# A change to a kernel

A Trainium2 kernel in raw Bass. Each change is traced through the code before it is run; then its result is given, and at the end why.

## The inputs

From the reference program:

~~~python
D_MODEL = 1024
BATCH = 1
SEQ = 2048
DEPTH = 1
DEC_BATCH = 1
DEC_SEQ = 64
PAST_LEN = 512
CHUNK = 64
QBLOCK = 128
HEAD_DIM = 64
N_HEADS = (D_MODEL // 2) // HEAD_DIM
N_KV_HEADS = 2
IDX_HEADS = 8
IDX_DIM = 32
TOPK_MAX = 256
MEM_TOKENS = 256
MEM_HEADS = 4
MEM_WIDTH = MEM_HEADS * HEAD_DIM
POOL_WIDTH = D_MODEL // 4
POOL_GROUPS = 4
POOL_WINDOWS = (2, 4, 8, 16)
POOL_HIST = 15
ATTN_WIDTH = N_HEADS * HEAD_DIM
MIX_WIDTH = POOL_WIDTH + ATTN_WIDTH + MEM_WIDTH
D_FF = 2816
CONV_W = 3
ROPE_THETA = 500000.0
ROT_DIM = HEAD_DIM // 4
IDX_ROT_DIM = IDX_DIM // 4
EPS = 1e-6
SPLITS = (POOL_WIDTH, N_HEADS * HEAD_DIM, N_KV_HEADS * HEAD_DIM, N_KV_HEADS * HEAD_DIM,
          IDX_HEADS * IDX_DIM, IDX_DIM, IDX_HEADS, MEM_WIDTH)
IN_WIDTH = sum(SPLITS)
kernel_name = "hybrid_pool_dsa_memory_streaming_step"
~~~

The reference program's inputs, by name, type and shape:

~~~text
x_prompt: float32 [1, 2048, 1024]
x_sample: float32 [1, 64, 1024]
mem_prompt: float32 [1, 256, 1024]
cache_k: float32 [1, 1, 512, 2, 64]
cache_v: float32 [1, 1, 512, 2, 64]
cache_kidx: float32 [1, 1, 512, 32]
cache_mem_k: float32 [1, 1, 256, 4, 64]
cache_mem_v: float32 [1, 1, 256, 4, 64]
state_pool: float32 [1, 1, 15, 256]
state_ffn_conv: float32 [1, 1, 2, 5632]
norm1: float32 [1, 1024]
w_in: float32 [1, 1024, 1576]
q_norm: float32 [1, 64]
k_norm: float32 [1, 64]
pool_w: float32 [1, 4, 64, 64]
pool_scale: float32 [1, 256]
mem_norm: float32 [1, 1024]
w_mem_k: float32 [1, 1024, 256]
w_mem_v: float32 [1, 1024, 256]
mem_q_norm: float32 [1, 64]
mem_k_norm: float32 [1, 64]
w_out: float32 [1, 1024, 1024]
norm2: float32 [1, 1024]
w_up: float32 [1, 1024, 5632]
conv_w: float32 [1, 3, 5632]
conv_b: float32 [1, 5632]
w_down: float32 [1, 2816, 1024]
~~~

## The kernel

This version passes the check below. Parts that the changes do not touch are left out, as marked.

~~~python
import math
import numpy as np
from contextlib import ExitStack
import concourse.bass as bass
import concourse.mybir as mybir
from concourse.alu_op_type import AluOpType as ALU
F32, F32R, I32 = mybir.dt.float32, mybir.dt.float32r, mybir.dt.int32
ACT = mybir.ActivationFunctionType
AX = mybir.AxisListType
P = 128
D, SEQ, TS, PAST = 1024, 2048, 64, 512
ROWS = SEQ + TS
KC = D // P
NB = SEQ // P
HD, NH, NKV = 64, 8, 2
GQ = NH // NKV
IH, ID = 8, 32
MT, MH = 256, 4
PW, PG, HIST = 256, 4, 15
WINDOWS = (2, 4, 8, 16)
FF = 2816
FT = FF // P
CHUNK = 64
EPS = 1e-6
U0, Q0, K0, V0, QI0, KI0, WI0, QM0, INW = 0, 256, 768, 896, 1024, 1280, 1312, 1320, 1576
RAW = 3
GROUPS = ((0, 512), (512, 1024), (1024, 1320), (1320, 1576))
LS = PAST + TS
TOPK_P, TOPK_S = min(256, SEQ // 4), min(256, LS // 4)
SLOT_Q, SLOT_QI, SLOT_QM, SLOT_K, SLOT_KI = 0, 8, 16, 20, 22
NSLOT = 23
# ... lines 32 to 35 left out
RING = 3
# ... lines 37 to 40 left out
    def __init__(self, eng, sem, done=0):
        self.eng, self.sem, self.done = eng, sem, done
    def step(self, instruction):
        instruction.then_inc(self.sem, 1)
        self.done = self.done + 1
        self.eng.wait_ge(self.sem, self.done)
RSQRT_SEED = 1597463007.0
def rsqrt(dve, st, r, v, t, signal=None):
    st.step(dve.tensor_scalar(r.bitcast(I32), v.bitcast(I32), -0.5, RSQRT_SEED, ALU.mult, ALU.add))
    for i in range(4):
        st.step(dve.tensor_tensor(t, r, r, ALU.mult))
        st.step(dve.scalar_tensor_tensor(t, t, -0.5, v, ALU.mult, ALU.mult))
        last = dve.scalar_tensor_tensor(r, t, 1.5, r, ALU.add, ALU.mult)
# ... lines 54 to 61 left out
class Pool_:
    def __init__(self, nc, ctx, tag):
        self.nc, self.ctx, self.tag = nc, ctx, tag
    def sb(self, name, shape, dt=F32):
        return self.ctx.enter_context(self.nc.sbuf_tensor(f"{self.tag}_{name}", shape, dt))
    def ps(self, name, shape, dt=F32):
        return self.ctx.enter_context(self.nc.psum_tensor(f"{self.tag}_{name}", shape, dt))
    def sem(self, name):
        return self.ctx.enter_context(self.nc.semaphore(f"{self.tag}_{name}"))
# ... lines 71 to 73 left out
        def _(pool):
            used = sorted(nc.released_uncleared_semaphores)
            assert used == list(range(used[0], used[-1] + 1))
            pool.sem_clear(range(used[0], used[-1] + 1))
def phase_memory(nc, t, keep):
    with ExitStack() as ctx:
        m = Pool_(nc, ctx, "mem")
        mem = m.sb("mem", [P, 2, D])
        wraw = m.sb("wraw", [P, KC, 512])
        whi, wlo = m.sb("whi", [P, KC, 512], F32R), m.sb("wlo", [P, KC, 512], F32R)
        gain = m.sb("gain", [P, KC])
# ... lines 85 to 88 left out
        junk = m.sb("junk", [P, D])
        ss, rs, tmp = m.sb("ss", [P, 2]), m.sb("rs", [P, 2]), m.sb("tmp", [P, 8])
        ssh, rsh = m.sb("ssh", [P, 8]), m.sb("rsh", [P, 8])
        xhi, xlo = m.sb("xhi", [P, KC, P], F32R), m.sb("xlo", [P, KC, P], F32R)
# ... lines 93 to 98 stand in the diff
        dve_steps, pool_steps, stored = m.sem("dve"), m.sem("pool"), m.sem("stored")
        ident = keep["ident"]
        LOADS = 11
        block = ctx.enter_context(nc.Block())
        @block.sync
        def _(sp):
# ... lines 105 to 117 left out
            for dst, src in loads:
                sp.dma_start(dst, src, allow_slow_non_contiguous=len(dst.shape) == 2).then_inc(loaded, 16)
# ... lines 120 to 126 stand in the diff
                    dst = t[name].rearrange("l b (m p) h d -> (l b m) p (h d)", p=P)[i]
                    sp.dma_start(dst, kv[:, i, 256 * n:256 * n + 256]).then_inc(stored, 16)
            sp.wait_ge(stored, 64)
        @block.gpsimd
        def _(pool):
            pool.memset(ident[:, :], 0.0).then_inc(pool_steps, 1)
            pool.wait_ge(pool_steps, 1)
            pool.affine_select(out=ident[:, :], in_=ident[:, :], compare_op=ALU.not_equal, fill=1.0, base=0,
                               pattern=[[-1, P]], channel_multiplier=1).then_inc(ident_ready, 1)
        @block.scalar
        def _(act):
            act.wait_ge(loaded, 16 * LOADS)
            for i in range(2):
                act.activation(junk[:, :], mem[:, i, :], ACT.Square, accum_out=ss[:, i:i + 1]).then_inc(squares, 1)
                act.wait_ge(squares, i + 1)
            for c in range(KC):
                act.activation(whi[:, c, :], wraw[:, c, :], ACT.Identity, scale=gain[:, c:c + 1]).then_inc(w_hi, 1)
            for i in range(2):
                act.wait_ge(xt, i + 1)
                if i:
                    act.wait_ge(product, i)
                for h in range(2):
                    ins = act.activation(xhi[:, 4 * h:4 * h + 4, :], ps_x[:, 512 * h:512 * h + 512].rearrange("p (c n) -> p c n", n=P), ACT.Copy)
                ins.then_inc(x_hi, 1)
        @block.tensor
        def _(pe):
            pe.wait_ge(ident_ready, 1)
            pe.wait_ge(loaded, 16 * LOADS)
            for i in range(2):
                if i:
                    pe.wait_ge(x_lo, i)
                for c in range(KC):
                    ins = pe.transpose(ps_x[:, P * c:P * c + P], mem[:, i, P * c:P * c + P], ident[:, :])
                ins.then_inc(xt, 1)
                pe.wait_ge(x_lo, i + 1)
                pe.wait_ge(w_lo, KC)
                for c in range(KC):
                    for n, (a, b) in enumerate(((xhi, whi), (xhi, wlo), (xlo, whi))):
                        ins = pe.matmul(ps_kv[:, i, :], a[:, c, :], b[:, c, :], start=(c == 0 and n == 0), stop=(c == KC - 1 and n == 2))
                ins.then_inc(product, 1)
            for g in range(7):
                pe.wait_ge(stacked, (1, 2, 3, 4, 5, 5, 6)[g])
                if g >= 2:
                    pe.wait_ge(kept, g - 1)
# ... lines 171 to 176 stand in the diff
            dve.wait_ge(squares, 2)
            st.step(dve.tensor_scalar(ss[:, :], ss[:, :], 1.0 / D, EPS, ALU.mult, ALU.add))
            rsqrt(dve, st, rs[:, :], ss[:, :], tmp[:, 0:2])
            for c in range(KC):
                dve.wait_ge(w_hi, c + 1)
                dve.scalar_tensor_tensor(wlo[:, c, :], wraw[:, c, :], gain[:, c:c + 1], whi[:, c, :].bitcast(F32),
                                         ALU.mult, ALU.subtract).then_inc(w_lo, 1)
# ... lines 184 to 206 left out
            for g in range(7):
                dve.wait_ge(turned, g + 1)
                src = ps_t[:, g % 2, :].rearrange("p (s n) -> p s n", n=P)
                if g < 4:
                    ins = dve.tensor_copy(keep["mkT"][:, g // 2, :, P * (g % 2):P * (g % 2) + P], src)
# ... lines 212 to 214 left out
                        ins = dve.tensor_copy(dst, ps_t[:, g % 2, :].rearrange("p (c h n) -> p h c n", h=NKV, n=P)[:, j])
# ... lines 216 to 221 stand in the diff
    last = dve.tensor_tensor(out[:, :, n:2 * n], x, out[:, :, 0:n].bitcast(F32), ALU.subtract)
    if signal is not None:
        last.then_inc(signal, 1)
def split_index(dve, st, out, x, key, signal=None):
    hi, lo = ((0, 2), (1, 3)) if key else ((0, 1), (2, 3))
    part = lambda n: out[:, :, ID * n:ID * n + ID]
    for n in hi:
        first = dve.tensor_copy(part(n), x)
    st.step(first)
    for n in lo:
# ... lines 232 to 237 stand in the diff
    with ExitStack() as ctx:
        m = Pool_(nc, ctx, "proj")
        wraw, w_loaded = keep["w_in"], keep["w_in_loaded"]
# ... lines 241 to 259 stand in the diff
        consts, gain_loaded = m.sem("consts"), m.sem("gain_loaded")
        w_hi, w_lo = m.sem("w_hi"), m.sem("w_lo")
# ... lines 262 to 265 left out
        heads_ready, turned, read_act = m.sem("heads_ready"), m.sem("turned"), m.sem("read_act")
        stored = [m.sem("stored0"), m.sem("stored1")]
        cleared, turned_stored, dve_steps, old_ready, pool_out = m.sem("cleared"), m.sem("turned_stored"), m.sem("dve"), m.sem("old_ready"), m.sem("pool_out")
        ident = keep["ident"]
# ... lines 270 to 315 left out
        block = ctx.enter_context(nc.Block())
        @block.sync
        def _(sp):
            def load_rows(n, u, T):
                sp.dma_start(x[0:T, u, :], xrows("x_prompt", "x_sample", "b (n p) d -> (b n) p d", n, T)).then_inc(x_loaded[u], 16)
            def load_rope(n, u, T):
                if T == P:
                    src = t["rope_table"][0:SEQ].rearrange("(n p) w -> n p w", p=P)[bass.ds(n, 1)].rearrange("n p w -> p (n w)")
                else:
                    src = t["rope_table"][PAST:LS]
# ... lines 326 to 334 stand in the diff
                (band0[:, :, :], t["band_first"].rearrange("g p n -> p g n")),
                (band_old[96:P, :, :], t["band_old"].rearrange("g p n -> p g n")),
                (u_old_s[P - HIST:P, :], t["state_pool"].rearrange("l b r w -> (l b r) w")),
# ... lines 338 to 340 left out
            ):
                sp.dma_start(dst, src, allow_slow_non_contiguous=len(dst.shape) == 2).then_inc(consts, 16)
# ... lines 343 to 362 left out
            def store_turned(n, u, T, i):
                sp.wait_ge(read_act, N_T * (n + 1))
                sp.dma_start(t["sT"][bass.ds(n, 1)].rearrange("n p (s w) -> p (n s) w", w=P)[:, :, 0:T], sT[:, :, 0:T].bitcast(F32)).then_inc(turned_stored, 16)
                at = bass.ds(n * P, P) if T == P else slice(SEQ, ROWS)
# ... lines 367 to 369 left out
                if isinstance(n, int) and n >= NB - 1:
                    name = "new_pool_prompt" if T == P else "new_pool_sample"
                    sp.dma_start(t[name].rearrange("l b r w -> (l b r) w"), pr[T - HIST:T, u, U0:Q0]).then_inc(pool_out, 16)
# ... lines 373 to 375 left out
            sp.wait_ge(stored[0], 16 * STORES * (NB // 2 + 1))
            sp.wait_ge(stored[1], 16 * STORES * (NB // 2))
            sp.wait_ge(turned_stored, 32 * (NB + 1))
            sp.wait_ge(pool_out, 32)
        @block.gpsimd
        def _(pool):
            pool.memset(pool_w[:, :, :], 0.0).then_inc(cleared, 1)
            pool.memset(u_old_s[:, :], 0.0).then_inc(cleared, 1)
        @block.scalar
        def _(act):
# ... lines 386 to 393 stand in the diff
                    ins = act.activation(xhi[:, 4 * h:4 * h + 4, 0:T], ps_x[:, 512 * h:512 * h + 512].rearrange("p (c n) -> p c n", n=P)[:, :, 0:T], ACT.Copy)
                ins.then_inc(x_hi, 1)
            def square(n, u, T, i):
                act.wait_ge(x_loaded[u], 16 * (i + 1))
                act.wait_ge(squares, n)
                act.activation(junk[0:T, :], x[0:T, u, :], ACT.Square, accum_out=ss[0:T, u:u + 1]).then_inc(squares, 1)
            def first_square(n, u, T, i):
                if isinstance(n, int) and n == 0:
# ... lines 402 to 407 stand in the diff
                    act.wait_ge(old_ready, n)
                for g, (a, b) in enumerate(GROUPS):
                    if g == 1 and not (isinstance(n, int) and n == NB):
                        square(n + 1, 1 - u, TS if isinstance(n, int) and n + 1 == NB else P, i + u)
                    if g == 3 and not (isinstance(n, int) and n == 0):
                        place_heads(n - 1, P)
                    act.wait_ge(product, 4 * n + g + 1)
                    act.activation(pr[0:T, u, a:b], ps_g[0:T, g, 0:b - a], ACT.Identity, scale=rs[0:T, u:u + 1]).then_inc(product_read, 1)
            def place_heads(n, T):
                act.wait_ge(turned_stored, 32 * n)
                for g in range(6):
                    k = min(4, NSLOT - 4 * g)
                    act.wait_ge(turned, N_T * n + g + 1)
                    src = ps_t[:, g % 2, :].rearrange("p (s n) -> p s n", n=P)[:, 0:k, 0:T]
                    act.activation(sT[:, 4 * g:4 * g + k, 0:T], src, ACT.Copy).then_inc(read_act, 1)
# ... lines 423 to 435 left out
        def _(pe):
# ... lines 437 to 465 left out
            def mix_pool(n, u, T, i):
# ... lines 467 to 471 left out
                first = isinstance(n, int) and n == 0
# ... lines 473 to 477 left out
                ins.then_inc(turned, 1)
# ... lines 479 to 481 left out
                ins.then_inc(turned, 1)
            pipeline(main=product_of, turn=turn, finish=mix_pool, loop=pe.Fori)
        @block.vector
        def _(dve):
            st = Steps(dve, dve_steps)
            st.step(dve.memset(u_old[:, :], 0.0))
            dve.memset(tmp[:, :], 0.0).then_inc(old_ready, 1)
# ... lines 489 to 495 stand in the diff
                st.step(dve.tensor_scalar(hgain[:, 10, :], hgain[:, 10, :], HD ** -0.5, None, ALU.mult))
# ... lines 497 to 508 left out
            def rotate(x1, x2, both, cos, sin, w):
# ... lines 510 to 514 left out
                last = dve.tensor_tensor(both, a, b, ALU.add)
# ... lines 516 to 553 left out
class Rows:
    def __init__(self, n):
# ... lines 556 to 560 left out
        self.keep = TOPK_S if self.sample else (TOPK_P if self.S > TOPK_P else 0)
        self.groups = [self.tiles[a:a + 4] for a in range(0, len(self.tiles), 4)]
        self.units = [self.segs[a:a + 2] for a in range(0, len(self.segs), 2)]
        self.at = SEQ if self.sample else P * n
BLOCKS = [Rows(n) for n in range(NB + 1)]
def phase_attend(nc, t, keep):
    with ExitStack() as ctx:
# ... lines 568 to 578 stand in the diff
        firsts, idle = m.sb("firsts", [P, 2, 9]), m.sb("idle", [P, 1])
        top, beyond = firsts[:, 0, 0:8], firsts[:, 1, :]
# ... lines 581 to 583 left out
        wanted = m.sb("wanted", [P, 8])
        ps_i, ps_l = m.ps("ps_i", [P, 512]), m.ps("ps_l", [P, 4, 512])
# ... lines 586 to 598 stand in the diff
        qi_loaded, index_keys_loaded = [m.sem("qi_loaded0"), m.sem("qi_loaded1")], m.sem("index_keys_loaded")
        tables_loaded, first_keys = m.sem("tables_loaded"), m.sem("first_keys")
        raw_scores, relu_ready, paired = m.sem("raw_scores"), m.sem("relu_ready"), m.sem("paired")
        seg_kept, scores_taken, pool_steps = m.sem("seg_kept"), m.sem("scores_taken"), m.sem("pool")
        logits, masked, exp_done = m.sem("logits"), m.sem("masked"), m.sem("exp_done")
        turned, copied, pv_done, rows_ready = m.sem("turned"), [m.sem("copied0"), m.sem("copied1")], m.sem("pv_done"), m.sem("rows_ready")
        stored, dve_steps, tie_steps, general_steps = m.sem("stored"), m.sem("dve"), m.sem("ties"), m.sem("general")
        ident = keep["ident"]
# ... lines 607 to 610 left out
        segs_before, units_before, groups_before = [0], [0], [0]
# ... lines 612 to 650 left out
        def copy_groups(act, b, h, between=None, exponentials=None):
            count = len(b.groups) if h < NH else 2
            for g in range(count):
# ... lines 654 to 676 left out
                for w, dst, src in pieces:
                    src = src.rearrange("p (s n) -> p s n", n=P)[:, :, 0:b.T]
# ... lines 679 to 684 left out
        block = ctx.enter_context(nc.Block())
        @block.sync
        def _(sp):
            sT = t["sT"].rearrange("n p (s w) -> s p n w", w=P)
# ... lines 689 to 698 left out
            def load_index(n):
# ... lines 700 to 704 left out
                src = t["sT"][n].rearrange("p (s w) -> p s w", w=P)
                sp.dma_start(qi[:, u, :, 0:b.T].bitcast(F32), src[:, SLOT_QI:SLOT_QI + IH, 0:b.T]).then_inc(qi_loaded[u], 16)
            def load(b):
# ... lines 708 to 710 left out
                src = t["sT"][b.n].rearrange("p (s w) -> p s w", w=P)
# ... lines 712 to 718 left out
            sp.dma_start(kiT[:, :].rearrange("p (n w) -> p n w", w=P).bitcast(F32), sT[SLOT_KI, :, 0:NB]).then_inc(index_keys_loaded, 16)
# ... lines 720 to 726 left out
            for b in BLOCKS:
# ... lines 728 to 730 left out
                    sp.wait_ge(copied[e], count)
# ... lines 732 to 738 stand in the diff
            def weigh(b, s, half):
                w = b.segs[s][1] - b.segs[s][0]
                group = 2 * (index_segs(b) + s) + half
                at = relu[0:b.T, group % RING, :, 0:w]
                pool.wait_ge(relu_ready, 4 * group + 4)
                weights = keep["w8"][0:b.T, b.n, 4 * half:4 * half + 4].unsqueeze(2).broadcast_to([b.T, 4, w])
                st.step(pool.tensor_tensor(at, at, weights, ALU.mult))
                return at
            for b in BLOCKS[2:]:
                for s, (lo, hi) in enumerate(b.segs):
                    first_four, last_four = weigh(b, s, 0), weigh(b, s, 1)
                    pool.tensor_tensor(last_four, first_four, last_four, ALU.add).then_inc(paired, 1)
                    pool.wait_ge(paired, index_segs(b) + s + 1)
                    st.step(pool.tensor_tensor(last_four[:, 0:2], last_four[:, 0:2], last_four[:, 2:4], ALU.add))
                    if s == 0 and b.n >= 4:
                        pool.wait_ge(scores_taken, b.n - 3)
                    pool.tensor_tensor(scores[0:b.T, b.n % 2, lo:hi], last_four[:, 0], last_four[:, 1], ALU.add).then_inc(seg_kept, 1)
            pool.wait_ge(seg_kept, segs_before[-1] - segs_before[2])
# ... lines 757 to 914 left out
        def _(dve):
            st = Steps(dve, dve_steps)
            def pick(b, part):
                T, S = b.T, b.S
# ... lines 919 to 977 left out
            def leave_out_rest(b, own):
                T, S = b.T, b.S
# ... lines 980 to 1046 left out
            def divide(b, q):
# ... lines 1048 to 1052 left out
                src = ps_o[0:T, :].rearrange("p (h d) -> p h d", d=P)
                dst = rows[0:T, 256 * q:256 * q + 256].rearrange("p (h d) -> p h d", d=HD)
                scale = inv[0:T, u, 4 * q:4 * q + 4].unsqueeze(2).broadcast_to([T, 4, HD])
# ... lines 1056 to 1080 left out
HALF = ROWS // 2
NS, SUB = 3, HALF // 3
PROMPT_1 = SEQ - HALF
EDGES = [(a, min(a + P, HALF)) for a in range(0, HALF, P)]
def first(i):
    return isinstance(i, int) and i == 0
# ... lines 1087 to 1096 left out
        steps.done = start + (count - (peel - 1)) * per
def row_tiles(ch, starts):
    tiles = []
    cuts = sorted(set(starts) | ({PROMPT_1} if ch else set()) | {HALF})
    for lo, hi in zip(cuts[:-1], cuts[1:]):
        for a in range(lo, hi, P):
            w = min(P, hi - a)
# ... lines 1104 to 1110 stand in the diff
        tiles = row_tiles(ch, [SUB * s for s in range(NS)])
        early = ch
        xs = m.sb("xs", [P, 2, len(tiles), P])
        sq, acc = m.sb("sq", [P, 2, HALF]), m.sb("acc", [P, HALF])
# ... lines 1115 to 1121 stand in the diff
        pool_steps, dve_steps = m.sem("pool"), m.sem("dve")
        block = ctx.enter_context(nc.Block())
        @block.sync
        def _(sp):
            def load(i):
# ... lines 1127 to 1136 stand in the diff
                    for r, (_, w, kind, row) in enumerate(tiles):
                        sp.dma_start(xs[0:w, u, r, :], t[f"x_{kind}"][0, row:row + w, bass.ds((2 * i + u) * P, P)]).then_inc(x_loaded[u], 16)
            iterations(sp, load, KC // 2, peel=2)
            for half in range(2):
                sp.wait_ge(w_lo[half], KC // 2 - early)
                sp.dma_start(raw_up[:, half, :, :], up_columns(t, half, 0)).then_inc(up_loaded[half], 16)
        @block.gpsimd
        def _(pool):
            st = Steps(pool, pool_steps)
            def split(hi, lo, raw, ready):
                st.step(pool.tensor_tensor(hi, raw, ones[:, 0:1].unsqueeze(1).broadcast_to([P, KC, P]), ALU.mult))
                pool.tensor_tensor(lo, raw, hi.bitcast(F32), ALU.subtract).then_inc(ready, 1)
            def body(i):
# ... lines 1150 to 1156 stand in the diff
            iterations(pool, body, KC // 2, steps=st, peel=2)
            for q in range(4):
                e, half = q // 2, q % 2
                pool.wait_ge(up_loaded[half], 16)
                if q >= 2:
                    pool.wait_ge(product[q - 2], KC // 2)
                split(up_hi[:, q], up_lo[:, q], raw_up[:, half, :, P * e:P * e + P], up_ready)
            pool.wait_ge(up_ready, 4)
        @block.tensor
        def _(pe):
            def columns(i):
                for u in range(2):
                    if not (first(i) and early):
                        pe.wait_ge(w_lo[u], i + 1 - early)
                    if not first(i):
                        pe.wait_ge(kept[u], i)
                    for k in range(KC):
                        pe.wait_ge(mix_lo, k + 1)
                        for n, (a, b) in enumerate(((whi, nhi), (whi, nlo), (wlo, nhi))):
                            for s in range(NS):
                                pe.matmul(ps_h[:, u, s, 0:SUB], a[:, u, k, :], b[:, k, SUB * s:SUB * s + SUB], start=(k == 0 and n == 0), stop=False)
                    pe.wait_ge(x_loaded[u], 16 * len(tiles) * (i + 1))
                    for r, (col, w, _, _) in enumerate(tiles):
                        s, o = col // SUB, col % SUB
                        ins = pe.matmul(ps_h[:, u, s, o:o + w], xs[0:w, u, r, :], ident[0:w, 0:w], start=False, stop=(o + w == SUB))
                    ins.then_inc(product[u], 1)
            iterations(pe, columns, KC // 2, peel=2)
            for u in range(2):
                pe.wait_ge(added[u], KC // 2)
            for j, (lo, hi) in enumerate(EDGES):
                ins = pe.matmul(ps_n[0:hi - lo, j:j + 1], acc[:, lo:hi], ones[:, 0:1], start=True, stop=True)
            ins.then_inc(summed, 1)
        @block.scalar
# ... lines 1190 to 1196 stand in the diff
                    act.wait_ge(product[u], i + 1)
                    if not first(i):
                        act.wait_ge(added[u], i)
                    src = ps_h[:, u, :, 0:SUB]
                    act.activation(sq[:, u, :].rearrange("p (s n) -> p s n", s=NS), src, ACT.Square)
                    act.activation(hT[:, bass.ds(2 * i + u, 1), :].rearrange("p c (s n) -> p (c s) n", s=NS), src, ACT.Copy).then_inc(kept[u], 1)
            iterations(act, keep, KC // 2)
        @block.vector
        def _(dve):
# ... lines 1206 to 1208 left out
            for k in range(KC):
                dve.wait_ge(mix_hi, k + 1)
# ... lines 1211 to 1226 left out
            for j in range(len(EDGES)):
                ins = dve.tensor_scalar(diag[:, j, :], ident[:, :], rs[:, j:j + 1], None, ALU.mult)
            ins.then_inc(scaled, 1)
            dve.wait_ge(scaled, 1)
def up_columns(t, half, it):
# ... lines 1232 to 1240 stand in the diff
        raw_down, gain = m.sb("raw_down", [P, 2, D]), m.sb("gain", [P, KC])
        down_hi, down_lo = m.sb("down_hi", [P, 2, D], F32R), m.sb("down_lo", [P, 2, D], F32R)
        a_hi, a_lo = m.sb("a_hi", [P, 2, HALF], F32R), m.sb("a_lo", [P, 2, HALF], F32R)
        up = m.sb("up", [P, HALF + 4])
        gv = m.sb("gv", [P, 2, HALF])
        idle = m.sb("idle", [P, 2])
        taps = m.sb("taps", [P, 8, 2])
# ... lines 1248 to 1250 left out
        tap_ready, convolved, gated, a_full, a_high, a_ready = (m.sem(n) for n in ("tap_ready", "convolved", "gated", "a_full", "a_high", "a_ready"))
# ... lines 1252 to 1254 left out
        mixed = [m.sem(f"mixed{k}") for k in range(KC)]
        wide = ps_u[:, 1, :, :].rearrange("p s n -> p (s n)")
        y_turned, y_kept, stored = m.sem("y_turned"), m.sem("y_kept"), [m.sem("stored0"), m.sem("stored1")]
        NIT = FT // 2
        runs = [(0, HALF, 2)] if ch == 0 else [(0, PROMPT_1, 2), (PROMPT_1, HALF, 4)]
        out_tiles = row_tiles(ch, [0])
        block = ctx.enter_context(nc.Block())
        @block.sync
        def _(sp):
            sp.dma_start(gain[:, :], t["norm2"].rearrange("l (c p) -> p (l c)", p=P), allow_slow_non_contiguous=True).then_inc(gain_loaded, 16)
            def load(it):
                if not first(it):
                    for half in range(2):
                        if not (isinstance(it, int) and it == 1):
                            sp.wait_ge(up_ready, 4 * it - 5 + half)
                        sp.dma_start(raw_up[:, half, :, :], up_columns(t, half, it)).then_inc(raw_loaded[half], 16)
                if not first(it):
                    sp.wait_ge(down_ready, it)
                sp.dma_start(raw_down[:, :, :], t["w_down"].rearrange("l (f p) d -> p (l f) d", p=P)[:, bass.ds(it * 2, 2), :]).then_inc(down_loaded, 16)
            iterations(sp, load, NIT, peel=2)
            if ch == 0:
                for u in range(2):
# ... lines 1277 to 1283 stand in the diff
            sp.wait_ge(stored[0], 16 * ((len(out_tiles) + 1) // 2))
            sp.wait_ge(stored[1], 16 * (len(out_tiles) // 2))
            if ch == 0:
                for k in range(KC):
                    sp.wait_ge(mixed[k], 16)
        @block.gpsimd
        def _(pool):
# ... lines 1291 to 1310 left out
            for c in range(1, KC, 2):
                pool.wait_ge(n_hi, c + 1)
                pool.tensor_tensor(nlo[:, c, :], gv[:, c % 2, :], nhi[:, c, :].bitcast(F32), ALU.subtract).then_inc(n_lo[1], 1)
            iterations(pool, body, NIT, steps=st, peel=2)
            split_down(NIT - 1)
            if ch == 0:
# ... lines 1317 to 1322 stand in the diff
        def _(pe):
            def unit(it, q):
                half = q % 2
                if not first(it):
                    pe.wait_ge(up_ready, 4 * it + q - 3)
                if not (first(it) and q < 2):
# ... lines 1329 to 1372 left out
        def _(act):
            def body(it):
                act.wait_ge(tap_ready, it + 1)
                for q in range(4):
# ... lines 1377 to 1389 left out
                    act.activation(gv[:, half, :].rearrange("p (s n) -> p s n", s=NS), ps_u[:, half, :, 0:SUB], ACT.Identity,
                                   scale=taps[:, 4 + half, e:e + 1], bias=taps[:, 6 + half, e:e + 1]).then_inc(based, 1)
# ... lines 1392 to 1409 left out
        def _(dve):
# ... lines 1411 to 1443 left out
            def add(it):
                for j in range(KC * NS):
                    c, s = j // NS, j % NS
                    dve.wait_ge(partial[j % 2], it * (KC * NS // 2) + (j // 2 + 1))
                    at = hT[:, c, SUB * s:SUB * s + SUB]
                    dve.tensor_tensor(at, at, ps_d[:, j % 2, 0:SUB], ALU.add).then_inc(partial_read[j % 2], 1)
            dve.wait_ge(gain_loaded, 16)
            dve.wait_ge(spread, 1)
            for c in range(KC):
                if c >= 2:
                    dve.wait_ge(n_lo[c % 2], c // 2)
                dve.scalar_tensor_tensor(gv[:, c % 2, :], hT[:, c, :], gain[:, c:c + 1], wide[:, 0:HALF], ALU.mult, ALU.mult).then_inc(normed, 1)
                if c % 2:
                    dve.wait_ge(n_hi, c)
                    dve.tensor_tensor(nlo[:, c - 1, :], gv[:, 0, :], nhi[:, c - 1, :].bitcast(F32), ALU.subtract).then_inc(n_lo[0], 1)
            for u in range(2):
# ... lines 1460 to 1497 stand in the diff
        FU = 2 * FT
        rows = m.sb("rows", [2 * FU, 2, P])
        ps = m.ps("ps", [2 * FU, 2, 512])
        turned, kept, stored = m.sem("turned"), m.sem("kept"), m.sem("stored")
        block = ctx.enter_context(nc.Block())
        @block.tensor
        def _(pe):
            for n in range(2):
                pe.transpose(ps[:, n, 0:P], hist[n][:, :, :].rearrange("p j f -> p (j f)"), ident[:, :]).then_inc(turned, 1)
        @block.vector
        def _(dve):
            dve.wait_ge(turned, 2)
            dve.tensor_copy(rows[:, :, :], ps[:, :, 0:P]).then_inc(kept, 1)
        @block.sync
        def _(sp):
            sp.wait_ge(kept, 1)
            for n, kind in enumerate(("prompt", "sample")):
                sp.dma_start(t[f"new_conv_{kind}"].rearrange("l b j (f p) -> (l b j f) p", p=P), rows[:, n, :]).then_inc(stored, 16)
            sp.wait_ge(stored, 32)
OUTPUTS = (
# ... lines 1518 to 1520 left out
    ("new_pool_prompt", (1, 1, HIST, PW)), ("new_conv_prompt", (1, 1, 2, 2 * FF)),
    ("new_k_sample", (1, 1, TS, NKV, HD)), ("new_v_sample", (1, 1, TS, NKV, HD)), ("new_kidx_sample", (1, 1, TS, ID)),
    ("new_pool_sample", (1, 1, HIST, PW)), ("new_conv_sample", (1, 1, 2, 2 * FF)),
)
def program(nc, t):
    t["sT"] = nc.dram_tensor("scratch_sT", (NB + 1, P, NSLOT * P), F32).ap()
# ... lines 1527 to 1535 stand in the diff
                "mkT": k.sb("mkT", [P, 2, MH, MT], F32R),
# ... lines 1537 to 1564 stand in the diff
    lo, hi = -8.0, 8.0
    for _ in range(60):
# ... lines 1567 to 1569 left out
def constants():
# ... lines 1571 to 1579 left out
    band, first, old = [], [], []
# ... lines 1581 to 1609 left out
~~~

## The check

Each version is built for the chip and then run in the instruction-level simulator with its race detector on. The run must end, and the outputs must be finite and agree with the reference within bounds. A version can fail by a data race, a semaphore race, a deadlock, NaN or inf, wrong values, a read of memory that it has not written, or a refusal by the build. The simulator fills memory that was never written with NaN and refuses most reads of bytes that still belong to an earlier tile.

## Change 1, to the kernel above

~~~diff
--- before.py
+++ after.py
@@ -93,6 +93,10 @@
         kv = m.sb("kv", [P, 2, 512])
         stack = m.sb("stack", [P, 28, P], F32R)
         ps_x, ps_kv, ps_t = m.ps("ps_x", [P, D]), m.ps("ps_kv", [P, 2, 512]), m.ps("ps_t", [P, 2, 512])
+        FU = 2 * FT
+        ones, conv, hist = keep["conv"]
+        taps, before, ps_c = m.sb("taps", [P, 2, P]), m.sb("before", [2 * FU, P]), m.ps("ps_c", [P, 3, 2 * FU])
+        taps_loaded, taps_turned, taps_kept = m.sem("taps_loaded"), m.sem("taps_turned"), m.sem("taps_kept")
         loaded, ident_ready, w_hi, w_lo = m.sem("loaded"), m.sem("ident"), m.sem("w_hi"), m.sem("w_lo")
         squares, xt, x_hi, x_lo, product = m.sem("squares"), m.sem("xt"), m.sem("x_hi"), m.sem("x_lo"), m.sem("product")
         rstd_ready, kv_out, stacked, turned, kept = m.sem("rstd"), m.sem("kv_out"), m.sem("stacked"), m.sem("turned"), m.sem("kept")
@@ -120,7 +124,15 @@
             sp.dma_start(keep["pool_scale"][:, :], t["pool_scale"].rearrange("l (c p) -> p (l c)", p=P),
                          allow_slow_non_contiguous=True).then_inc(loaded, 16)
             for c in range(RAW):
-                sp.dma_start(keep["w_in"][:, c, :], w_in_tile(t, c)).then_inc(keep["w_in_loaded"][c], 16)
+                sp.dma_start(raw_chunk(keep, c), w_in_tile(t, c)).then_inc(keep["w_in_loaded"][c], 16)
+            src_w = t["conv_w"].rearrange("l j (f p) -> (l j f) p", p=P)
+            src_b = t["conv_b"].rearrange("l (f p) -> (l f) p", p=P)
+            sp.dma_start(taps[0:2 * FU, 0, :], src_w[0:2 * FU]).then_inc(taps_loaded, 16)
+            sp.dma_start(taps[0:FU, 1, :], src_w[2 * FU:3 * FU]).then_inc(taps_loaded, 16)
+            sp.dma_start(taps[FU:2 * FU, 1, :], src_b).then_inc(taps_loaded, 16)
+            sp.dma_start(before[:, :], t["state_ffn_conv"].rearrange("l b j (f p) -> (l b j f) p", p=P)).then_inc(taps_loaded, 16)
+            for c in range(RAW, KC):
+                sp.dma_start(raw_chunk(keep, c), w_in_tile(t, c)).then_inc(keep["w_in_loaded"][c], 16)
             for i in range(2):
                 sp.wait_ge(kv_out, i + 1)
                 for n, name in enumerate(("new_mem_k_prompt", "new_mem_v_prompt")):
@@ -171,6 +183,10 @@
                 for s in range(4):
                     ins = pe.transpose(ps_t[:, g % 2, P * s:P * s + P], stack[:, 4 * g + s, :].bitcast(F32), ident[:, :])
                 ins.then_inc(turned, 1)
+            pe.wait_ge(taps_loaded, 64)
+            for n in range(3):
+                src = before[:, :] if n == 2 else taps[0:2 * FU, n, :]
+                pe.transpose(ps_c[:, n, :], src, ident[0:2 * FU, 0:2 * FU]).then_inc(taps_turned, 1)
         @block.vector
         def _(dve):
             st = Steps(dve, dve_steps)
@@ -216,6 +232,13 @@
                 else:
                     ins = dve.tensor_copy(keep["kisT"][:, 0:512], ps_t[:, g % 2, :])
                 ins.then_inc(kept, 1)
+            dve.wait_ge(taps_turned, 3)
+            for n in range(2):
+                dve.tensor_copy(conv[:, 4 * n:4 * n + 4, :].rearrange("p j f -> p (j f)"), ps_c[:, n, :]).then_inc(taps_kept, 1)
+            dve.tensor_copy(hist[1][:, :, :].rearrange("p j f -> p (j f)"), ps_c[:, 2, :]).then_inc(taps_kept, 1)
+            dve.memset(hist[0][:, :, :], 0.0).then_inc(taps_kept, 1)
+            dve.memset(ones[:, :], 1.0).then_inc(taps_kept, 1)
+            dve.wait_ge(taps_kept, 5)
             dve.wait_ge(kept, 7)
 def split_rows(dve, st, out, x, n, signal=None):
     st.step(dve.tensor_copy(out[:, :, 0:n], x))
@@ -232,6 +255,10 @@
         last = dve.tensor_tensor(part(n), x, part(hi[0]).bitcast(F32), ALU.subtract)
     if signal is not None:
         last.then_inc(signal, 1)
+def raw_chunk(keep, c):
+    if c < RAW:
+        return keep["w_in"][:, c, :]
+    return keep["long"][:, INW * (c - RAW):INW * (c - RAW) + INW]
 def w_in_tile(t, c):
     return t["w_in"].rearrange("l (c p) n -> c p (l n)", p=P)[c]
 def phase_project(nc, t, keep):
@@ -241,19 +268,20 @@
         whi, wlo = m.sb("whi", [P, KC, INW], F32R), m.sb("wlo", [P, KC, INW], F32R)
         gain = m.sb("gain", [P, KC])
         hgain = m.sb("hgain", [P, 14, HD])
-        x = m.sb("x", [P, 2, D])
+        short, long = keep["short"], keep["long"]
+        x = short[:, 0:2 * D].rearrange("p (u n) -> p u n", u=2)
         rope = m.sb("rope", [P, 2, 48])
         xhi, xlo = m.sb("xhi", [P, KC, P], F32R), m.sb("xlo", [P, KC, P], F32R)
-        pr = m.sb("pr", [P, 2, INW])
-        qn = m.sb("qn", [P, 2, 14, HD])
+        pr = long[:, 0:2 * INW].rearrange("p (u n) -> p u n", u=2)
+        qn = long[:, 2 * INW:2 * INW + 28 * HD].rearrange("p (u h d) -> p u h d", u=2, d=HD)
         stack = wraw[:, :, :].rearrange("p a n -> p (a n)")[:, 0:NSLOT * P].rearrange("p (s n) -> p s n", n=P).bitcast(F32R)
-        sT = m.sb("sT", [P, NSLOT, P], F32R)
-        junk = m.sb("junk", [P, D], mybir.dt.bfloat16)
+        sT = long[:, 2 * INW + 28 * HD:2 * INW + 28 * HD + NSLOT * P].rearrange("p (s n) -> p s n", n=P).bitcast(F32R)
+        junk = long[:, 2 * INW + 28 * HD + NSLOT * P:2 * INW + 28 * HD + NSLOT * P + D // 2].bitcast(mybir.dt.bfloat16)
         rot = m.sb("rot", [P, 2, 10, 16])
         ss, rs, tmp = m.sb("ss", [P, 2]), m.sb("rs", [P, 2]), m.sb("tmp", [P, 16])
         ssh, rsh = m.sb("ssh", [P, 14]), m.sb("rsh", [P, 14])
-        u_old, u_old_s = m.sb("u_old", [P, PW]), m.sb("u_old_s", [P, PW])
-        band, band0, band_old = m.sb("band", [P, PG, P]), m.sb("band0", [P, PG, P]), m.sb("band_old", [P, PG, P])
+        u_old, u_old_s = (short[:, at:at + PW] for at in (2 * D, 2 * D + PW))
+        band, band0, band_old = (short[:, 2 * D + 2 * PW + at * PG * P:2 * D + 2 * PW + (at + 1) * PG * P].rearrange("p (g n) -> p g n", n=P) for at in range(3))
         pool_w = m.sb("pool_w", [P, 2, P])
         zT, poolT = m.sb("zT", [P, 2, P]), m.sb("poolT", [P, 2, P])
         ps_x, ps_g, ps_t = m.ps("ps_x", [P, D]), m.ps("ps_g", [P, 4, 512]), m.ps("ps_t", [P, 2, 512])
@@ -326,9 +354,6 @@
                 sp.dma_start(rope[0:T, u, :], src).then_inc(rope_loaded[u], 16)
             load_rows(0, 0, P)
             sp.dma_start(gain[:, :], t["norm1"].rearrange("l (c p) -> p (l c)", p=P), allow_slow_non_contiguous=True).then_inc(gain_loaded, 16)
-            for c in range(RAW, KC):
-                sp.wait_ge(w_lo, c - RAW + 1)
-                sp.dma_start(wraw[:, c % RAW, :], w_in_tile(t, c)).then_inc(w_loaded[c % RAW], 16)
             sp.wait_ge(cleared, 2)
             for dst, src in (
                 (band[:, :, :], t["band"].rearrange("g p n -> p g n")),
@@ -386,8 +411,8 @@
             def split_weights():
                 act.wait_ge(gain_loaded, 16)
                 for c in range(KC):
-                    act.wait_ge(w_loaded[c % RAW], 16 * (c // RAW + 1))
-                    act.activation(whi[:, c, :], wraw[:, c % RAW, :], ACT.Identity, scale=gain[:, c:c + 1]).then_inc(w_hi, 1)
+                    act.wait_ge(w_loaded[c], 16)
+                    act.activation(whi[:, c, :], raw_chunk(keep, c), ACT.Identity, scale=gain[:, c:c + 1]).then_inc(w_hi, 1)
             def turn(n, u, T, i):
                 act.wait_ge(xt, n + 1)
                 for h in range(2):
@@ -402,6 +427,8 @@
                     square(n, u, T, i)
             def scale(n, u, T, i):
                 act.wait_ge(rstd, n + 1)
+                if isinstance(n, int) and n == 0:
+                    act.wait_ge(w_lo, KC)
                 if not (isinstance(n, int) and n < 2):
                     act.wait_ge(stored[u], 16 * STORES * i)
                     act.wait_ge(turned, N_T * (n - 1))
@@ -489,7 +516,7 @@
             def split_weights():
                 for c in range(KC):
                     dve.wait_ge(w_hi, c + 1)
-                    dve.scalar_tensor_tensor(wlo[:, c, :], wraw[:, c % RAW, :], gain[:, c:c + 1], whi[:, c, :].bitcast(F32),
+                    dve.scalar_tensor_tensor(wlo[:, c, :], raw_chunk(keep, c), gain[:, c:c + 1], whi[:, c, :].bitcast(F32),
                                              ALU.mult, ALU.subtract).then_inc(w_lo, 1)
                 dve.wait_ge(consts, 16 * NCONST)
                 st.step(dve.tensor_scalar(hgain[:, 0, :], hgain[:, 0, :], HD ** -0.5, None, ALU.mult))
@@ -568,11 +595,12 @@
         m = Pool_(nc, ctx, "att")
         kT, kiT = m.sb("kT", [P, NKV, SEQ], F32R), m.sb("kiT", [P, SEQ], F32R)
         v = m.sb("v", [P, NB, NKV * HD])
+        long, qi_at = keep["long"], RING * 4 * 512
         qi = m.sb("qi", [P, 2, IH, P], F32R)
         qa = m.sb("qa", [P, 2, 12, P], F32R)
         qb = m.sb("qb", [P, 2, 12, P], F32R)
-        relu = m.sb("relu", [P, RING, 4, 512])
-        scores, work = m.sb("scores", [P, 2, SEQ]), m.sb("work", [P, SEQ])
+        relu = long[:, 0:qi_at].rearrange("p (r h n) -> p r h n", r=RING, n=512)
+        scores, work = keep["short"].rearrange("p (u n) -> p u n", u=2), m.sb("work", [P, SEQ])
         mask = m.sb("mask", [P, 2, SEQ])
         probs = m.sb("probs", [P, 3, SEQ])
         pT = m.sb("pT", [P, 2, NB, P])
@@ -586,13 +614,13 @@
         stats, moments, sigma = m.sb("stats", [P, 4, 6]), m.sb("moments", [P, 2]), m.sb("sigma", [P, 1])
         quantiles, back = m.sb("quantiles", [P, NB + 1]), m.sb("back", [P, 1])
         signs, minus = m.sb("signs", [P, HALVINGS + 1]), m.sb("minus", [P, HALVINGS + 1])
-        sign_junk = m.sb("sign_junk", [P, SEQ], mybir.dt.bfloat16)
+        sign_junk = long[:, qi_at:qi_at + SEQ // 2].bitcast(mybir.dt.bfloat16)
         point_ready, signs_summed = m.sem("point_ready"), m.sem("signs_summed")
         bound, above, place = m.sb("bound", [P, 1]), m.sb("above", [P, 1]), m.sb("place", [P, 1])
         failed, failedT, failures = m.sb("failed", [P, 32]), m.sb("failedT", [P, 32]), m.sb("failures", [P, 1], I32)
         peaks, neg = m.sb("peaks", [P, 2, 1]), m.sb("neg", [P, 2, 12])
         sums, inv = m.sb("sums", [P, 2, 12]), m.sb("inv", [P, 2, 12])
-        rows = m.sb("rows", [P, 768])
+        rows = long[:, KC * HALF - 768:KC * HALF]
         rowsT = m.sb("rowsT", [P, 6, P])
         ps_p, ps_o = m.ps("ps_p", [P, 2, 512]), m.ps("ps_o", [P, 512])
         keys_loaded, q_loaded = m.sem("keys_loaded"), [m.sem("q_loaded0"), m.sem("q_loaded1")]
@@ -732,7 +760,17 @@
                 sp.dma_start(t["mixT"][PW:D, b.at:b.at + b.T].rearrange("(c p) n -> p c n", p=P), rowsT[:, :, 0:b.T]).then_inc(stored, 16)
                 if b.n + 2 <= NB:
                     load(BLOCKS[b.n + 2])
+                if b.n == NB - 1:
+                    sp.wait_ge(scores_taken, NB - 1)
+                    sp.wait_ge(seg_kept, segs_before[-1] - segs_before[2])
+                    sp.wait_ge(stored, 16 * (HALF // P + 1))
+                    feed = keep["feed"]
+                    load_mixed(sp, t, 0, long.rearrange("p (k n) -> p k n", n=HALF), feed["mixed"], range(KC - 1))
+                    for u in range(2):
+                        tile = keep["short"].rearrange("p (u c n) -> p u c n", u=2, n=2 * P)[:, u, :, 0:P]
+                        sp.dma_start(tile, out_columns(t, u)).then_inc(feed["w"][u], 16)
             sp.wait_ge(stored, 16 * len(BLOCKS))
+            load_mixed(sp, t, 0, long.rearrange("p (k n) -> p k n", n=HALF), keep["feed"]["mixed"], range(KC - 1, KC))
         @block.gpsimd
         def _(pool):
             st = Steps(pool, pool_steps)
@@ -1104,7 +1142,7 @@
             sample = ch == 1 and a >= PROMPT_1
             tiles.append((a, w, "sample" if sample else "prompt", a - PROMPT_1 if sample else HALF * ch + a))
     return tiles
-def phase_mix(nc, t, ch, ident, ones, hT, nhi, nlo, raw_up, up_hi, up_lo, diag):
+def phase_mix(nc, t, ch, ident, ones, hT, nhi, nlo, raw_up, up_hi, up_lo, diag, begun):
     with ExitStack() as ctx:
         m = Pool_(nc, ctx, f"mix{ch}")
         whi, wlo = up_hi[:, 2:4], up_lo[:, 2:4]
@@ -1115,7 +1153,7 @@
         ss, rs, tmp = m.sb("ss", [P, len(EDGES)]), m.sb("rs", [P, len(EDGES)]), m.sb("tmp", [P, len(EDGES)])
         ps_h, ps_n = m.ps("ps_h", [P, 2, NS, 512]), m.ps("ps_n", [P, 512])
         pair = lambda name: [m.sem(f"{name}{u}") for u in range(2)]
-        mixed, mix_hi, mix_lo = [m.sem(f"mixed{k}") for k in range(KC)], m.sem("mix_hi"), m.sem("mix_lo")
+        mix_hi, mix_lo = m.sem("mix_hi"), m.sem("mix_lo")
         up_loaded, up_ready = [m.sem("up_loaded0"), m.sem("up_loaded1")], m.sem("up_ready")
         w_loaded, x_loaded, w_lo, product, kept, added = (pair(n) for n in ("w_loaded", "x_loaded", "w_lo", "product", "kept", "added"))
         summed, scaled = m.sem("summed"), m.sem("scaled")
@@ -1127,10 +1165,8 @@
                 for u in range(2):
                     if not (first(i) or early and isinstance(i, int) and i == 1):
                         sp.wait_ge(w_lo[u], i - early)
-                    if not (first(i) and early):
+                    if not first(i):
                         sp.dma_start(raw_up[:, u, :, 0:P], out_columns(t, 2 * i + u)).then_inc(w_loaded[u], 16)
-                if first(i) and ch == 0:
-                    load_mixed(sp, t, ch, nlo, mixed)
                 for u in range(2):
                     if not first(i):
                         sp.wait_ge(product[u], i)
@@ -1150,7 +1186,10 @@
                 if first(i) and early:
                     return
                 for u in range(2):
-                    pool.wait_ge(w_loaded[u], 16 * (i + 1 - early))
+                    if first(i):
+                        pool.wait_ge(begun["w"][u], 16)
+                    else:
+                        pool.wait_ge(w_loaded[u], 16 * i)
                     if not first(i):
                         pool.wait_ge(product[u], i)
                     split(whi[:, u], wlo[:, u], raw_up[:, u, :, 0:P], w_lo[u])
@@ -1190,7 +1229,7 @@
         def _(act):
             for k in range(KC):
                 if ch == 0:
-                    act.wait_ge(mixed[k], 16)
+                    act.wait_ge(begun["mixed"][k], 16)
                 act.activation(nhi[:, k, :], nlo[:, k, :].bitcast(F32), ACT.Copy).then_inc(mix_hi, 1)
             def keep(i):
                 for u in range(2):
@@ -1232,9 +1271,9 @@
     return t["w_up"].rearrange("l (c p) (h n) -> p (l h) c n", p=P, h=2)[:, half, :, bass.ds(it * (2 * P), 2 * P)]
 def out_columns(t, i):
     return t["w_out"].rearrange("l (c p) n -> p (l c) n", p=P)[:, :, bass.ds(i * P, P)]
-def load_mixed(sp, t, ch, nlo, mixed):
-    for k in range(KC):
-        sp.dma_start(nlo[:, k, :].bitcast(F32), t["mixT"][P * k:P * k + P, HALF * ch:HALF * ch + HALF]).then_inc(mixed[k], 16)
+def load_mixed(sp, t, ch, mix, mixed, chunks=range(KC)):
+    for k in chunks:
+        sp.dma_start(mix[:, k, :], t["mixT"][P * k:P * k + P, HALF * ch:HALF * ch + HALF]).then_inc(mixed[k], 16)
 def phase_feed(nc, t, ch, ident, ones, hT, nhi, nlo, raw_up, up_hi, up_lo, diag, conv, hist):
     with ExitStack() as ctx:
         m = Pool_(nc, ctx, f"ffn{ch}")
@@ -1277,7 +1316,7 @@
                     sp.wait_ge(up_ready, 4 * (NIT - 1) - 1 + u)
                     sp.dma_start(raw_up[:, u, :, 0:P], out_columns(t, u)).then_inc(raw_loaded[u], 16)
                 sp.wait_ge(unit_done, 4 * NIT)
-                load_mixed(sp, t, 1, nlo, mixed)
+                load_mixed(sp, t, 1, nlo[:, :, :].bitcast(F32), mixed)
             for i, (_, w, kind, row) in enumerate(out_tiles):
                 sp.wait_ge(y_kept, i + 1)
                 sp.dma_start(t[f"y_{kind}"][0, row:row + w, :], gv[0:w, i % 2, 0:D]).then_inc(stored[i % 2], 16)
@@ -1317,6 +1356,7 @@
                 for u in range(2):
                     pool.wait_ge(raw_loaded[u], 16 * NIT)
                     pool.wait_ge(unit_done, 4 * NIT)
+                    pool.wait_ge(a_ready, 2 * NIT)
                     split(up_hi[:, 2 + u], up_lo[:, 2 + u], raw_up[:, u, :, 0:P], up_ready)
                 pool.wait_ge(up_ready, 4 * NIT - 2)
         @block.tensor
@@ -1460,38 +1500,6 @@
                 dve.memset(idle[:, u:u + 1], 0.0).then_inc(partial_read[u], 1)
             iterations(dve, body, NIT, steps=st)
             add(NIT - 1)
-def load_conv(nc, t, ident, ones, conv, hist):
-    with ExitStack() as ctx:
-        m = Pool_(nc, ctx, "conv")
-        FU = 2 * FT
-        rows = m.sb("rows", [P, 2, P])
-        before = m.sb("before", [2 * FU, P])
-        ps = m.ps("ps", [P, 3, 512])
-        loaded, turned, done = m.sem("loaded"), m.sem("turned"), m.sem("done")
-        block = ctx.enter_context(nc.Block())
-        src_w = t["conv_w"].rearrange("l j (f p) -> (l j f) p", p=P)
-        src_b = t["conv_b"].rearrange("l (f p) -> (l f) p", p=P)
-        @block.sync
-        def _(sp):
-            sp.dma_start(rows[0:2 * FU, 0, :], src_w[0:2 * FU]).then_inc(loaded, 16)
-            sp.dma_start(rows[0:FU, 1, :], src_w[2 * FU:3 * FU]).then_inc(loaded, 16)
-            sp.dma_start(rows[FU:2 * FU, 1, :], src_b).then_inc(loaded, 16)
-            sp.dma_start(before[:, :], t["state_ffn_conv"].rearrange("l b j (f p) -> (l b j f) p", p=P)).then_inc(loaded, 16)
-        @block.tensor
-        def _(pe):
-            pe.wait_ge(loaded, 64)
-            for n in range(3):
-                src = before[:, :] if n == 2 else rows[0:2 * FU, n, :]
-                pe.transpose(ps[:, n, 0:2 * FU], src, ident[0:2 * FU, 0:2 * FU]).then_inc(turned, 1)
-        @block.vector
-        def _(dve):
-            dve.wait_ge(turned, 3)
-            for n in range(2):
-                dve.tensor_copy(conv[:, 4 * n:4 * n + 4, :].rearrange("p j f -> p (j f)"), ps[:, n, 0:2 * FU]).then_inc(done, 1)
-            dve.tensor_copy(hist[1][:, :, :].rearrange("p j f -> p (j f)"), ps[:, 2, 0:2 * FU]).then_inc(done, 1)
-            dve.memset(hist[0][:, :, :], 0.0).then_inc(done, 1)
-            dve.memset(ones[:, :], 1.0).then_inc(done, 1)
-            dve.wait_ge(done, 5)
 def store_conv(nc, t, ident, hist):
     with ExitStack() as ctx:
         m = Pool_(nc, ctx, "tail")
@@ -1527,9 +1535,15 @@
     t["mixT"] = nc.dram_tensor("scratch_mixT", (D, ROWS), F32).ap()
     with ExitStack() as ctx:
         ident = ctx.enter_context(nc.sbuf_tensor("ident", [P, P], F32))
+        f = Pool_(nc, ctx, "feed")
+        ones = f.sb("ones", [P, P])
+        conv = f.sb("conv", [P, 8, FT])
+        hist = [f.sb(f"hist{n}", [P, 2, 2 * FT]) for n in range(2)]
+        early = {"mixed": [f.sem(f"mixed{k}") for k in range(KC)], "w": [f.sem("w0"), f.sem("w1")]}
         with ExitStack() as attention:
             k = Pool_(nc, attention, "keep")
             keep = {
+                "long": k.sb("long", [P, KC * HALF]), "short": k.sb("short", [P, 4 * KC * P]),
                 "ident": ident,
                 "ksT": k.sb("ksT", [P, NKV, LS], F32R), "kisT": k.sb("kisT", [P, LS], F32R),
                 "vs": k.sb("vs", [P, 5, NKV * HD]),
@@ -1537,28 +1551,25 @@
                 "mv": k.sb("mv", [P, 2, 2, MH * HD]),
                 "w8": k.sb("w8", [P, NB + 1, IH]),
                 "pool_scale": k.sb("pool_scale", [P, 2]),
+                "feed": early,
+                "conv": (ones, conv, hist),
             }
             with ExitStack() as weights:
                 w = Pool_(nc, weights, "w")
-                keep.update(w_in=w.sb("in", [P, RAW, INW]), w_in_loaded=[w.sem(f"in_loaded{c}") for c in range(RAW)])
+                keep.update(w_in=w.sb("in", [P, RAW, INW]), w_in_loaded=[w.sem(f"in_loaded{c}") for c in range(KC)])
                 phase_memory(nc, t, keep)
                 phase_project(nc, t, keep)
             phase_attend(nc, t, keep)
         clear_semaphores(nc)
-        f = Pool_(nc, ctx, "feed")
+        nlo, raw_up = f.sb("nlo", [P, KC, HALF], F32R), f.sb("raw_up", [P, 2, KC, 2 * P])
         hT = f.sb("hT", [P, KC, HALF])
-        nhi, nlo = f.sb("nhi", [P, KC, HALF], F32R), f.sb("nlo", [P, KC, HALF], F32R)
-        ones = f.sb("ones", [P, P])
-        conv = f.sb("conv", [P, 8, FT])
-        hist = [f.sb(f"hist{n}", [P, 2, 2 * FT]) for n in range(2)]
-        load_conv(nc, t, ident, ones, conv, hist)
-        raw_up = f.sb("raw_up", [P, 2, KC, 2 * P])
+        nhi = f.sb("nhi", [P, KC, HALF], F32R)
         up_hi, up_lo = f.sb("up_hi", [P, 4, KC, P], F32R), f.sb("up_lo", [P, 4, KC, P], F32R)
         diag = f.sb("diag", [P, len(EDGES), P])
         for ch in range(2):
             if ch:
                 clear_semaphores(nc)
-            phase_mix(nc, t, ch, ident, ones, hT, nhi, nlo, raw_up, up_hi, up_lo, diag)
+            phase_mix(nc, t, ch, ident, ones, hT, nhi, nlo, raw_up, up_hi, up_lo, diag, early)
             phase_feed(nc, t, ch, ident, ones, hT, nhi, nlo, raw_up, up_hi, up_lo, diag, conv, hist)
         store_conv(nc, t, ident, hist)
 def normal_quantile(share):
~~~

### Trace

1. Hunks, in order.
- Memory phase: tiles `taps`, `before`, PSUM `ps_c`, three semaphores. All eight `w_in` chunks are issued, 3 to 7 into `keep["long"]`, plus four tap loads; three transposes; five DVE writes to `conv`, `hist`, `ones`.
- `raw_chunk` added.
- Project: `x`, `u_old*`, `band*` become views of `short`; `pr`, `qn`, `sT`, `junk` views of `long`. Refill loop removed, `w_loaded[c]` per chunk, `act.wait_ge(w_lo, KC)` at n = 0.
- Attend: `relu`, `sign_junk`, `rows` in `long`, `scores` in `short`; mix rows and two `w_out` tiles prefetched.
- Mix and feed: waits on `begun`, `load_mixed` takes a view, an `a_ready` wait. `load_conv` removed.
- `program`: allocation order, `early` semaphores.

2. Memory-phase taps. `taps_loaded` gets four DMAs of 16, and PE waits 64, the full sum. FU = 44, so each source is 88 rows and each output `ps_c[:, n, :]` is 128 x 88. `ps_c` takes 3*88*4 = 1056 bytes, one bank; with `ps_x` 2, `ps_kv` 2 and `ps_t` 2 that makes 7 of 8. The three transposes share that bank, and the Trainium skill says a `first_mm` clears bits and not data (PSUM page), so finished transposes survive. DVE reads only after `taps_turned` 3, so no PE write meets a DVE read there. `ident` is covered by PE's earlier `ident_ready` wait.

3. Do the removed `load_conv` results still exist under their names? 4*22 = 88 columns fill `conv[:, 4n:4n+4]`; `hist[1]` takes 2*44 = 88; `hist[0]` and `ones` are memset. Five increments, `wait_ge(taps_kept, 5)`. They are allocated outside the attention stack and passed on to mix and feed. Every consumer has its writer.

4. Early weights. Chunks 3..7 occupy floats 0..7879 of `long` (5*1576 = 7880, size 8*1056 = 8448). `w_loaded` has eight semaphores, each receiving 16 once, and ACT waits 16 on each. Nothing else in the memory phase touches `long`.

5. Views in project. `long`: `pr` 0..3151, `qn` 3152..4943, `sT` 4944..7887, `junk` 7888..8399. `junk` begins 8 floats past chunk 7, so the early Square at n = 0 cannot damage weights. Could `pr` overwrite an unread chunk? `scale` at n = 0 waits `w_lo` 8, DVE's last read, itself after `w_hi`. `qn` and `sT` derive from `pr`, hence later still. Does the added wait form a cycle? `w_lo` increments wait on `w_hi`, whose producer is ACT's own split, and with the refill loop removed SP no longer waits on `w_lo` here. The pipeline's call order is left out, but `pr` needs products of those weights anyway. `short`: 2048 + 512 + 1536 = 4096 exactly.

6. Space in project, in bytes. Base `ident` 512, `ones` 512, `conv` 704, `hist` 704 = 2432; `long` 33792 and `short` 16384; keep 4608+2304+2560+8192+4096+544+8 = 22312; `w_in` 18912: 93832. Then `whi`/`wlo` 100864, `gain` 32, `hgain` 3584, `rope` 384, `xhi`/`xlo` 8192, `rot` 1280, small 192, `pool_w` 1024, `zT`/`poolT` 2048: 211432. The SBUF page gives about 208 KiB. It fits with about 1,400 left on the printed tiles; padding and lines 270 to 315 are unseen.

7. Space in attend. 74920 + `kT` 16384, `kiT` 8192, `v` 8192, `qi` 8192, `qa`/`qb` 24576, `work` 8192, `mask` 16384, `probs` 24576, `pT` 16384 = 205992; `rowsT` 3072 gives 209064; small printed tiles near 900 bytes give about 209960. Some 3000 bytes remain; lines 581 to 583 are left out and could use part of it.

8. Attend views: `relu` 0..6143, `sign_junk` 6144..7167, `rows` 7680..8447. Disjoint. The project's stores from these bytes are drained by SP's final waits on `stored`, `turned_stored` and `pool_out`.

9. Prefetch at b.n = 15. Chunks 0..6 write floats 0..7391, over `relu` and `sign_junk`, not `rows`. `seg_kept` at its total means Pool's last reads of `relu` are done. `scores_taken` 15: Pool's wait of b.n-3 at block n guards block n-2, so block n gives count n-1 and block 16 gives 15. That increment for blocks 15 and 16 lies in left-out lines. Its use as the overwrite guard means score reads, the sign pass included, should precede it. Can block 16 proceed while SP waits? Its `load` is issued at b.n = 14 and block 15's store is already issued, so no printed SP action is owed.

10. Does the wait on `stored` 144 prove blocks 0..8 landed? Columns 0..1055 end inside block 8 (1024..1151), so nine stores are needed. The semaphore is shared by stores, and the DMA page warns that counts of overlapping transfers mix. `rowsT` has one slot, so a store should begin only after its predecessor was read out; that wait is left out. By b.n = 15 the count should already exceed 144. Rows below PW were drained in project. Chunk 7 (7392..8447) covers `rows` and is issued after 16*17.

11. Handover. `nlo` and `raw_up` are first allocations after attention closes, at the offsets of `long` and `short`: 8448 and 4096 floats, equal sizes. The tile view `(u c n)`, n = 256, `[:, u, :, 0:P]` equals `raw_up[:, u, :, 0:P]`. The `early` semaphores stay unreleased, so the clear omits them, and they sit below the released block, which keeps the contiguity assertion.

12. Mix. ch = 0: Pool waits `begun["w"][u]` 16 at i = 0, then `w_loaded` 16*i; SP loads from i = 1 after `w_lo` 1, so i = 1 waits 16 and i = 3 waits 48. ch = 1 returns at i = 0, and 16*i equals the former 16*(i+1-1). ACT waits `begun["mixed"][k]` only in ch = 0, as before.

13. Feed: `pool.wait_ge(a_ready, 2 * NIT)` is 22. Two `a` halves per iteration over 11 iterations agree with it; the increments are left out. `keep["short"].rearrange` and `long.rearrange` act on handles without a slice; the view syntax is available on tensors.

14. Weighing. No printed line gives a certain failure. The riskiest new access is the prefetch into `relu` and `scores` while attention still runs, closed by `sp.wait_ge(scores_taken, NB - 1)` with the `seg_kept` total. What remains is tight space and the unseen counts of `scores_taken` and `a_ready`. The forecast is that it passes.

Verdict before the run: it passes the check (chance of passing: 73 in 100).

### Result

The version read memory that it had not written, or went out of bounds.

~~~text
RuntimeError: Attempt to read data for sbuf tensor feed_nlo (id: 95) accessed memory that's potentially conflicting with
  - keep_long (line 66, 
~~~

## Trying a fix

The message, cut after "line 66,", says a read through `feed_nlo` reached bytes still belonging to `keep_long`. `load_mixed` fills those bytes in attention through `long`. The change's line `nlo, raw_up = f.sb("nlo", ...), f.sb("raw_up", ...)` then declares new tensors at the same offsets. ACT's wait on `begun["mixed"][k]` orders the copy from `nlo[:, k, :]` after the load, but equal addresses and a wait do not transfer ownership. `raw_up` has the same slip: its first two `out_columns` tiles are written through `short`, and Pool reads them in `split`. A repair must keep each prefetched buffer one tensor from writer to reader. Allocating both outside the attention stack and making `nlo` and `raw_up` views keeps the prefetch; reloading in `phase_mix` would undo it.

~~~diff
--- before.py
+++ after.py
@@ -1541,8 +1541,9 @@
         hist = [f.sb(f"hist{n}", [P, 2, 2 * FT]) for n in range(2)]
         early = {"mixed": [f.sem(f"mixed{k}") for k in range(KC)], "w": [f.sem("w0"), f.sem("w1")]}
+        long, short = f.sb("long", [P, KC * HALF]), f.sb("short", [P, 4 * KC * P])
         with ExitStack() as attention:
             k = Pool_(nc, attention, "keep")
             keep = {
-                "long": k.sb("long", [P, KC * HALF]), "short": k.sb("short", [P, 4 * KC * P]),
+                "long": long, "short": short,
                 "ident": ident,
                 "ksT": k.sb("ksT", [P, NKV, LS], F32R), "kisT": k.sb("kisT", [P, LS], F32R),
@@ -1562,5 +1563,6 @@
             phase_attend(nc, t, keep)
         clear_semaphores(nc)
-        nlo, raw_up = f.sb("nlo", [P, KC, HALF], F32R), f.sb("raw_up", [P, 2, KC, 2 * P])
+        nlo = long[:, :].rearrange("p (k n) -> p k n", n=HALF).bitcast(F32R)
+        raw_up = short[:, :].rearrange("p (u c n) -> p u c n", u=2, n=2 * P)
         hT = f.sb("hT", [P, KC, HALF])
         nhi = f.sb("nhi", [P, KC, HALF], F32R)
~~~

Writer and reader now name one tensor for the mix rows and one for the `w_out` tiles, so the ownership refusal should go. Sizes match: 8448 and 4096 floats, allocated in the same order, so no phase grows. New risks are matmul reads of `nlo` through an F32R view of an F32 tensor, and left-out lines that need a handle. The run stopped early in mix, so later counts such as `a_ready` remain untested. These leave a moderate risk. Chance of passing: 80 in 100.

The patched version was refused by the build.

~~~text
DOES NOT COMPILE: [INTERNAL_ERROR] [NCC_INLA001] Unhandled exception with message: === BIR verification failed ===
Reason: Instruction output is consumed by FP32r matmult I-17377 but is not rounded to FP32r
Instruction: I-70
Opcode: DMACopy
Instruction Source: (DMACopy: I-70)Source Kernel "kernel:"File "kernel.py",line 135
Output index: 0
Argument AP:
Access Pattern: [[8448,128],[1,1576]]
Offset: 0
Memory Location: {feed_long}@SB<0,18944>(128x33792)#Internal DebugInfo: <feed_long||[128, 8448]>
~~~

### A second try, on top of the first

The first try's diagnosis was not refuted: the build stopped before simulation, so its patch fell short. Its F32R view of `long` fed an FP32r matmul. The message names DMACopy I-70, offset 0, row 8448, count 1576, location `feed_long`: the `w_in` load through `raw_chunk`, chunk 3. It is never the operand, so every writer of that location is likely examined. The DMAs here into declared F32R tensors, such as `kiT` and the former `nlo`, pass through `bitcast(F32)`. `nlo` thus gets a tensor of its own again, declared F32R. There is no room for an additional 33792 bytes, but F32 `hT` has exactly that size and is written only after `product`. So `hT` becomes the view of `long`, and SP copies each prefetched row block into `nlo`. `raw_up` can remain a view of `short`.

~~~diff
--- before.py
+++ after.py
@@ -1154,5 +1154,5 @@
         ps_h, ps_n = m.ps("ps_h", [P, 2, NS, 512]), m.ps("ps_n", [P, 512])
         pair = lambda name: [m.sem(f"{name}{u}") for u in range(2)]
-        mix_hi, mix_lo = m.sem("mix_hi"), m.sem("mix_lo")
+        mixed, mix_hi, mix_lo = [m.sem(f"mixed{k}") for k in range(KC)], m.sem("mix_hi"), m.sem("mix_lo")
         up_loaded, up_ready = [m.sem("up_loaded0"), m.sem("up_loaded1")], m.sem("up_ready")
         w_loaded, x_loaded, w_lo, product, kept, added = (pair(n) for n in ("w_loaded", "x_loaded", "w_lo", "product", "kept", "added"))
@@ -1168,4 +1168,8 @@
                     if not first(i):
                         sp.dma_start(raw_up[:, u, :, 0:P], out_columns(t, 2 * i + u)).then_inc(w_loaded[u], 16)
+                if first(i) and ch == 0:
+                    for k in range(KC):
+                        sp.wait_ge(begun["mixed"][k], 16)
+                        sp.dma_start(nlo[:, k, :].bitcast(F32), hT[:, k, :]).then_inc(mixed[k], 16)
                 for u in range(2):
                     if not first(i):
@@ -1230,5 +1234,5 @@
             for k in range(KC):
                 if ch == 0:
-                    act.wait_ge(begun["mixed"][k], 16)
+                    act.wait_ge(mixed[k], 16)
                 act.activation(nhi[:, k, :], nlo[:, k, :].bitcast(F32), ACT.Copy).then_inc(mix_hi, 1)
             def keep(i):
@@ -1563,7 +1567,7 @@
             phase_attend(nc, t, keep)
         clear_semaphores(nc)
-        nlo = long[:, :].rearrange("p (k n) -> p k n", n=HALF).bitcast(F32R)
+        nlo = f.sb("nlo", [P, KC, HALF], F32R)
         raw_up = short[:, :].rearrange("p (u c n) -> p u c n", u=2, n=2 * P)
-        hT = f.sb("hT", [P, KC, HALF])
+        hT = long[:, :].rearrange("p (k n) -> p k n", n=HALF)
         nhi = f.sb("nhi", [P, KC, HALF], F32R)
         up_hi, up_lo = f.sb("up_hi", [P, 4, KC, P], F32R), f.sb("up_lo", [P, 4, KC, P], F32R)
~~~

No FP32r matmul printed reads `long` now, and `nlo` is again a declared F32R tensor filled by DMA, as before the change. ACT waits on all eight copies before its first write of `hT`, so their reads of `long` are over. Space is unchanged, since `hT` gives up its own tile. The risks are left-out uses of `hT` that need a handle, and the still untested feed phase with its `a_ready` count. Chance of passing: 80 in 100.

The patched version passed the check.

The pass confirms that the copies, their counts, and `hT` as a view of `long` satisfy build and simulator; the feed phase ran with its `a_ready` wait. The patched version was not run on a chip. The patch cures the refused read and keeps the early DRAM loads, but gives up the direct handover: eight SBUF copies now lie between the prefetch and ACT. No run tested the `raw_up` hunk alone.

## Why change 1 failed

The rule is the stated check's: most reads of bytes still belonging to an earlier tile are refused. Before the change, `load_mixed` filled `nlo` itself inside the mix phase. The first patch added a second fault: an FP32r matmul operand must lie in a location whose writers satisfy the build's rounding test, which a bitcast view of an F32 tensor did not.

By equal offsets and sizes, a chip would likely read change 1's prefetched bytes. The fault shown is therefore a breach of the simulator's ownership rule; no run shows a wrong value on a chip.

The trace in hindsight. Step 11 went wrong: "first allocations after attention closes, at the offsets of `long` and `short`: 8448 and 4096 floats, equal sizes." Its arithmetic holds, but equal addresses were taken to make the handover valid. The check's own words, "refuses most reads of bytes that still belong to an earlier tile", were not applied.

Step 12 checked only the counts of `begun["mixed"]` and `begun["w"]`, not whose handle the guarded reads use. Step 14 then called the overwrite of `relu` and `scores` the riskiest access, though its waits are unchanged in the patched version. Its "No printed line gives a certain failure" was false: the printed writes through `long` and the printed first reads through the newly allocated `nlo` break the check as stated. The byte totals of steps 6 and 7 recount correctly for the printed tiles.

To carry over. When a prefetch fills memory before the tensor that will read it is allocated, compare the handle of the write with the handle of the first read. Matching offsets, sizes and semaphores do not satisfy this simulator's ownership check. Where the reader is an FP32r matmul, check as well how every writer of that location writes it: an F32R view of a shared F32 tensor can be refused by the build.
